# A change to a kernel

A Trainium2 kernel in raw Bass. Each change is traced through the code before it is run; then its result is given, and at the end why.

## The inputs

From the reference program:

~~~python
D_MODEL = 1024
BATCH = 1
SEQ = 512
DEPTH = 1
MEM_LEN = 256
HEAD_DIM = 64
NSA_HEADS = 16
NSA_KV_GROUPS = 4
NSA_HPG = NSA_HEADS // NSA_KV_GROUPS
CMP_LEN = 32
CMP_STRIDE = 16
CMP_HIDDEN = 256
SEL_BLOCK = 64
SEL_TOPK = 8
WINDOW = 512
Q_BLOCK = 128
ROPE_THETA = 500000.0
ROPE_DIM = HEAD_DIM // 4
RNN_WIDTH = D_MODEL
RNN_BLOCKS = 16
RNN_BLOCK_DIM = RNN_WIDTH // RNN_BLOCKS
CONV_WIDTH = 4
RGLRU_C = 8.0
XATTN_HEADS = 4
XATTN_WIDTH = XATTN_HEADS * HEAD_DIM
D_FF = 4 * D_MODEL
N_BRANCHES = 3
RMS_EPS = 1e-6
NSA_Q = NSA_HEADS * HEAD_DIM
NSA_KV = NSA_KV_GROUPS * HEAD_DIM
NSA_GATES = NSA_HEADS * 3
IN_WIDTHS = (NSA_Q, NSA_KV, NSA_KV, NSA_KV, NSA_KV, NSA_KV, NSA_KV, NSA_GATES,
             RNN_WIDTH, RNN_WIDTH, XATTN_WIDTH, N_BRANCHES * D_MODEL)
D_IN = sum(IN_WIDTHS)
DEPTH_2 = 2
SSM_WIDTH = 512
SSM_GROUP = 16
SSM_GROUPS = SSM_WIDTH // SSM_GROUP
SSM_STATE = 64
LOG_DT_MIN = math.log(1e-3)
LOG_DT_MAX = math.log(1e-1)
ATTN_HEADS = 8
D_FF_2 = 2816
def setup_inputs(seed=0):
    out = dict(first_inputs(seed))
    for name, value in second_inputs(seed + 1).items():
        if name != "x":
            out[name + "_2"] = value
    return out
def setup_inputs(seed=0):
    import zlib
    import numpy as np
    out = dict(_drawn_inputs(seed))
    spreads = {}
    factors = {'g_mix': 7.248,
     'cmp_pos_k': 8.0,
     'cmp_pos_v': 28.111,
     'b_rg_a': 8.0,
     'b_rg_i': 8.0,
     'g_mem': 8.0,
     'g_mlp': 2.957,
     'g_final': 2.69,
     'mod_b_2': 2.959,
     'norm_pre_2': 4.381,
     'norm_post_2': 5.799,
     'ssm_a_re_2': 64.0,
     'ssm_a_im_2': 12.371,
     'ssm_log_dt_2': 17.417,
     'ssm_b_re_2': 22.168,
     'ssm_b_im_2': 27.854,
     'ssm_c_re_2': 24.095,
     'ssm_c_im_2': 24.708}
    for name, (base, spread) in spreads.items():
        noise = np.random.default_rng([zlib.crc32(name.encode()), seed]).standard_normal(out[name].shape)
        drawn = base * np.exp(spread * noise) if base else spread * noise
        out[name] = __import__('jax').numpy.asarray(drawn.astype(out[name].dtype))
    for name, factor in factors.items():
        out[name] = (out[name] * factor).astype(out[name].dtype)
    return out
~~~

## The kernel

This version passes the check below. Parts that the changes do not touch are left out, as marked.

~~~python
import itertools
import math
from contextlib import ExitStack
import numpy as np
import concourse.bass as bass
from concourse import mybir
F32 = mybir.dt.float32
F32R = mybir.dt.float32r
BF16 = mybir.dt.bfloat16
ALU = mybir.AluOpType
ACT = mybir.ActivationFunctionType
AX = mybir.AxisListType
# ... lines 13 to 20 left out
def _cols(table, items):
    at = 0
    for name, n in items:
        table[name] = (at, n)
# ... lines 25 to 31 stand in the diff
                 ("fb", 16), ("are", 64), ("aim", 64), ("ldt", 64), ("pos_k", 16), ("pos_v", 16)])
class Done:
    def __init__(self, tag, sem, marks):
        self.tag, self.sem, self.n, self.marks = tag, sem, 0, marks
    def up(self, *names):
        self.n += 1
        for x in names:
            self.marks[x] = (self.tag, self.n)
        return self.sem, 1
    def note(self, *names):
        for x in names:
            self.marks[x] = (self.tag, self.n)
# ... lines 44 to 46 left out
    def __init__(self, name, srcs, kts, w, tok=False, n=512, nt=4, raw=False, ring=True, wide=False):
        self.name, self.srcs, self.kts, self.w, self.tok, self.n, self.raw = name, srcs, kts, w, tok, n, raw
# ... lines 49 to 71 left out
def plan(A, ssm_in, ssm_out):
    S = []
# ... lines 74 to 112 left out
    before = None
# ... lines 114 to 117 left out
        st.split = []
# ... lines 119 to 125 left out
        st.first = not st.raw and (before is None or before.raw)
        before = st
# ... lines 128 to 132 left out
def program(nc, A, out, marks_in):
    marks = {}
    ctx = ExitStack()
    with ctx:
        def sb(name, shape, dt=F32):
            return ctx.enter_context(nc.sbuf_tensor(name, shape, dt))
        def sem(name):
            return ctx.enter_context(nc.semaphore(name))
        TE, AC, DV, PO = [Done(x, sem(f"{x}_done"), marks) for x in ("pe", "act", "dve", "pool")]
        dones = {d.tag: d for d in (TE, AC, DV, PO)}
        def at(*name):
            if marks_in is None:
                return TE.sem, 1
            tag, n = marks_in[name]
            return dones[tag].sem, n
# ... lines 148 to 150 left out
        hT = sb("hT", [128, 8, 512])
        XH = sb("XH", [128, 8, 512], F32R)
        XL = sb("XL", [128, 8, 512], F32R)
        wslots = [sb(f"w{i}", [128, 2048]) for i in range(3)]
        whl = [(sb(f"wh{i}", [128, 2048], F32R), sb(f"wl{i}", [128, 2048], F32R)) for i in range(2)]
        with nc.sbuf_tensor("rows0", [128, 512], F32R) as rows0, nc.sbuf_tensor("rows1", [128, 512], F32R) as rows1, \
                nc.sbuf_tensor("pick", [128, 8, 128], F32R) as pick:
            pass
        mreg = sb("mreg", [128, 2304])
# ... lines 160 to 170 stand in the diff
        with nc.sbuf_tensor("HH", [128, 8, 512], F32R) as HH, nc.sbuf_tensor("HL", [128, 8, 512], F32R) as HL, \
                nc.sbuf_tensor("YT", [128, 8, 512], F32) as YT:
            pass
        with nc.sbuf_tensor("lower", [128, 4096], F32), nc.sbuf_tensor("GH", [128, 4, 512], F32R) as GH, \
                nc.sbuf_tensor("GL", [128, 4, 512], F32R) as GL:
            pass
        BIG = sb("BIG", [128, 16384])
        pall = ctx.enter_context(nc.psum_tensor("pb", [128, 8 * 512], F32))
        banks = [pall[:, 512 * i:512 * i + 512] for i in range(8)]
# ... lines 180 to 188 left out
        st_of, stages = plan(A, ssm_in, ssm_out)
        def c(name, a=0, b=None, rows=128):
            o, n = CF[name]
            return cf[0:rows, o + a:o + (n if b is None else b)]
# ... lines 193 to 195 left out
        def p(name, i=0, n=1, rows=128):
            o, _ = PR[name]
            return pr[0:rows, o + i:o + i + n]
# ... lines 199 to 204 left out
        def last_mm(name):
            return at("mm", st_of[name].o[-1][-1])
        def newc(i, n=8):
            return cols[:, 64 + i:64 + i + n]
# ... lines 209 to 240 left out
        memT = big(6144, 8, 256)
# ... lines 242 to 249 left out
        Y = YT[:, :, :]
# ... lines 251 to 289 left out
        def barrier(own, eng, i):
            own.note(("bar", i, own.tag))
            eng.wait_ge(*own.now())
            for d in dones.values():
                if d is not own and (marks_in is None or marks_in[("bar", i, d.tag)][1] > 0):
                    eng.wait_ge(*at("bar", i, d.tag))
# ... lines 296 to 354 left out
        def _(pe):
# ... lines 356 to 374 left out
            def tokens(s, x, k, t):
                if s.name[0] == "u":
                    return x[:, k, t::4]
                return x[:, k, t * 128:t * 128 + 128]
            def wide_gemm(s, xh, xl, xw):
                tiles = s.o[0] + s.o[1]
                for t, half in ((0, 0), (1, 0), (0, 1), (1, 1), (2, 1), (3, 1), (2, 0), (3, 0)):
                    o = tiles[t]
                    if (t, half) in ((0, 0), (0, 1)):
                        pe.wait_ge(*at("lo", s.b[half]))
                    first = half == (0, 0, 1, 1)[t]
# ... lines 386 to 399 stand in the diff
                        yield False
                    else:
                        x.then_inc(*TE.up(("mm", o), *([("split_free", s.split[0]), ("split_free", s.split[0] + 2)]
# ... lines 403 to 407 left out
            def gemm(s, xh, xl=None, xw=None):
# ... lines 409 to 411 left out
                kts, w, n = s.kts, s.w, s.n
                for g, b in enumerate(s.b):
                    if s.raw:
                        pe.wait_ge(w_landed[b % 3], 16 * (b // 3 + 1))
                        hi = wslots[b % 3]
# ... lines 417 to 428 stand in the diff
                                if s.raw:
                                    x = mm(dst, xh[:, k, t * 128:t * 128 + 128], hi[:, cs], start=k == 0, stop=fin)
                                else:
                                    th, tl = tokens(s, xh, k, t), tokens(s, xl, k, t)
# ... lines 433 to 435 left out
                            else:
                                dst, cs = banks[o % 2][0:s.m, 0:n], slice(k * w + t * 128, k * w + t * 128 + s.m)
# ... lines 438 to 450 left out
            def run(s, xh, xl=None, xw=None, after=None):
                for whole in gemm(s, xh, xl, xw):
                    if whole:
# ... lines 454 to 469 stand in the diff
                    pe.wait_ge(*at("rope_out", r - 2))
# ... lines 471 to 503 left out
                values(n - 1, units[n - 1])
# ... lines 505 to 511 stand in the diff
            def rope_after(first):
                count = [first]
                def after():
                    if count[0] > first:
                        rot(count[0] - 1, 512, (count[0] - 1) % 2)
                    count[0] += 1
# ... lines 518 to 571 left out
                    x = nc.tensor.transpose(banks[b][0:64, i * 128:(i + 1) * 128], PcS[:, 64 * i:64 * i + 64], c("ident"))
# ... lines 573 to 663 left out
            count = [0]
            def after_r():
                if count[0]:
                    gates(count[0] - 1)
                count[0] += 1
            run(st_of["r"], XH, XL, None, after_r)
# ... lines 670 to 676 stand in the diff
                next(job)
            pe.wait_ge(*at("ev", st_of["mv"].o[-1][-1]))
            attend([cross_unit(n) for n in range(16)], job)
            barrier(TE, pe, "cross")
# ... lines 681 to 687 left out
                x.then_inc(*TE.up(("xo", j)))
# ... lines 689 to 729 stand in the diff
                spread(("y", r), 512)
                if r != (1, 2):
                    h_sums(r)
            def ffn(l, f):
                r = (l, 2 * f)
                i = 2 * l + f
                pre(r)
                extra = ssm_build(l) if f == 0 else iter(())
                def after():
                    next(extra, None)
                for q in range(3):
                    run(st_of[("in", i, q)], XH, XL, xw(r) if q == 0 else None, after)
                    run(st_of[("out", i, q)], HH, HL, hw(i, q), after)
                post(r)
# ... lines 744 to 804 left out
                    x = nc.tensor.transpose(banks[7][:, j * 64:(j + 1) * 64], ty[:, 7 - j, :], c("ident")[0:64, 0:64])
# ... lines 806 to 833 left out
            def key_scores(l, n):
                pr, kb = n // 4, n % 4
                q0 = 128 * kb
                pair = [banks[2 + 2 * (n % 3) + par] for par in range(2)]
# ... lines 838 to 849 left out
            def key_values(l, n):
# ... lines 851 to 853 left out
                if kb == 0 and pr >= 2:
                    pe.wait_ge(*at("gl", l, "a", pr - 2))
                pe.wait_ge(*at("weights", l, n, 1))
                for par in range(2):
                    h = 2 * pr + par
# ... lines 859 to 864 stand in the diff
                pre(r)
                jobs = {"u": gemm(st_of[("u", l)], XH, XL, xw(r)), "f": gemm(st_of[("f", l)], XH, XL),
                        "v": gemm(st_of[("mv", l)], XH, XL)}
# ... lines 868 to 878 left out
                tiles = itertools.count()
                def turn_f():
# ... lines 881 to 887 left out
                    if tile == 8:
                        pe.wait_ge(*at("log_f", l))
# ... lines 890 to 896 stand in the diff
                    x = nc.tensor.transpose(banks[4][:, 8 * t:8 * t + 8], tmps[6][0:8, t * 128:(t + 1) * 128],
                                            c("ident")[0:8, 0:8])
                x.then_inc(*TE.up(("cum_turn", l)))
                run(st_of[("mk", l)], XH, XL)
                for what, n in FOX_STEPS:
# ... lines 902 to 905 left out
                    elif what == "t":
                        if n < 16:
                            key_scores(l, n)
# ... lines 909 to 915 stand in the diff
                ffn(l, 1)
        @block.scalar
        def _(act):
# ... lines 919 to 925 left out
            def hi(s, g):
# ... lines 927 to 943 left out
            def run(s, fn):
                for _ in evict(s, fn):
                    pass
            def nothing(at_, o, bank):
                pass
            def squares(r, src, n, wait=None):
                for k in range(8):
                    if wait is not None:
                        wait(k)
                    if k >= 4:
                        act.wait_ge(*at("sq_mm", r, k - 4))
                    actf(tmps[k % 4][:, 0:n], src(k), ACT.Square).then_inc(*AC.up(("sq", r, k)))
# ... lines 956 to 964 stand in the diff
                actf(dst[:, k, :], x, ACT.Copy).then_inc(*AC.up(("xh", r, k)))
            squares("mix", lambda k: hT[:, k, :], 512)
# ... lines 967 to 973 stand in the diff
                    actf(dst(j), bank[:, 0:dst(j).shape[-1]], ACT.Copy).then_inc(*AC.up(("ev", o)))
                return fn
            run(st_of["v"], copy_to(lambda j: V[:, j, :]))
            def g_out(t, o, bank):
                act.wait_ge(*at("mm", o))
                actf(tmps[6][0:48, :], bank[0:48, :], ACT.Copy).then_inc(*AC.up(("ev", o), ("g_raw",)))
            run(st_of["g"], g_out)
            def rope_in(first, scale):
                def fn(j, o, bank):
                    r = first + j
                    act.wait_ge(*at("mm", o))
                    if r >= 2:
                        act.wait_ge(*at("rope_out", r - 2))
                    actf(tmps[2 * (r % 2)][:, :], bank[:, :], ACT.Copy, scale=scale).then_inc(
                        *AC.up(("ev", o), ("rope_in", r)))
# ... lines 989 to 1152 left out
            barrier(AC, act, "cross")
            for j in range(8):
                act.wait_ge(*at("xo", j))
                actf(yx[:, j, :], banks[3 + j % 2][:, :], ACT.Copy).then_inc(*AC.up(("yx", j)))
            for _ in job:
                pass
# ... lines 1159 to 1171 stand in the diff
            for q in range(4):
                def up_out(j, o, bank):
# ... lines 1174 to 1178 left out
                    actf(tmps[j % 3][:, :], bank[:, :], ACT.Relu).then_inc(*AC.up(("ev", o), ("relu", q, j)))
                    if j >= 1:
                        h_high(("mlp", q), j - 1, tmps[3 + (j - 1) % 3], at("squared", q, j - 1))
                    if j == 7:
                        h_high(("mlp", q), 7, tmps[3 + 7 % 3], at("squared", q, 7))
# ... lines 1184 to 1220 stand in the diff
                w = [tmps[5][:, 32 * i:32 * i + 32] for i in range(12)]
                dt, th, T_, s1, s2 = w[1], w[2], w[4], w[7], w[8]
# ... lines 1223 to 1278 left out
            def ffn(l, f, before):
                r = (l, 2 * f)
                i = 2 * l + f
                pre(r, before)
                extra = ssm_build(l) if f == 0 else iter(())
                for q in range(3):
                    def in_out(at_, o, bank):
                        j = 2 * (at_ // 4) + at_ % 2
                        if at_ % 4 < 2:
                            act.wait_ge(*at("mm", o))
                            if j >= 4:
                                act.wait_ge(*at("hl", i, q, j - 4))
                            actf(tmps[j % 4][:, :], bank[:, :], ACT.Silu).then_inc(*AC.up(("ev", o), ("silu", i, q, j)))
                        else:
                            h_high((i, q), j, tmps[j % 4], at("gu", i, q, j))
                        next(extra, None)
                    if q > 0:
                        act.wait_ge(*last_mm(("out", i, q - 1)))
                    run(st_of[("in", i, q)], in_out)
                    def y_out(j, o, bank):
                        if q == 0:
                            act.wait_ge(*at("mm", o))
                            actf(Y[:, j, :], bank[:, :], ACT.Copy).then_inc(*AC.up(("ev", o), ("y0", i, j)))
                        if q == 2:
                            y_square(r, j, at("y_new", i, j))
# ... lines 1304 to 1311 stand in the diff
                    act.wait_ge(*at("mm", o))
                    if at_ == 0:
                        act.wait_ge(*at("ssm_tables", l))
                    actf(ut[:, :, at_, :], bank[:, :].rearrange("p (g n) -> p g n", g=32), ACT.Copy).then_inc(*AC.up(("ev", o)))
                def f_out(j, o, bank):
                    act.wait_ge(*at("mm", o))
                    actf(tmps[6][0:8, :], bank[0:8, :], ACT.Copy).then_inc(*AC.up(("ev", o), ("f_in", l)))
# ... lines 1319 to 1365 left out
                    def fn(j, o, bank):
                        act.wait_ge(*at("mm", o))
                        actf(dst[:, j, :], bank[:, :], ACT.Copy, scale=scale).then_inc(*AC.up(("ev", o)))
# ... lines 1369 to 1430 left out
        def _(dve):
# ... lines 1432 to 1438 left out
            def own():
                dve.wait_ge(*DV.now())
# ... lines 1441 to 1489 left out
            def lo(s, g):
                b, i = s.b[g], s.split[g]
                dve.wait_ge(*at("hi", b))
                h, low = whl[i % 2]
# ... lines 1494 to 1508 left out
            def run(s, fn=None):
                for whole in evict(s, fn):
# ... lines 1511 to 1532 stand in the diff
                dve.wait_ge(*at("rot", r))
# ... lines 1534 to 1536 left out
            def k_out(r):
                rope(r, 512, r % 2, c("ropeS"))
                dst = (ksd, kwd)[r // 2]
# ... lines 1540 to 1710 left out
            run(st_of["r"], r_out)
# ... lines 1712 to 1720 stand in the diff
            def m_out(at_, o, bank):
# ... lines 1722 to 1751 left out
            barrier(DV, dve, "cross")
# ... lines 1753 to 1755 left out
            def add_h(j, o, bank):
# ... lines 1757 to 1777 stand in the diff
                own()
                ts(gc, mc[:, 8:16], 1.0, None, ALU.add).then_inc(*DV.up())
# ... lines 1780 to 1797 stand in the diff
                ts(gc, mc[:, 16:24], res, None, ALU.mult).then_inc(*DV.up())
# ... lines 1799 to 1819 stand in the diff
                w = [tmps[5][:, 32 * i:32 * i + 32] for i in range(12)]
                def pw(i):
                    return tmps[5][:, 384 + 32 * i:416 + 32 * i] if i < 4 else tmps[6][:, 32 * i - 128:32 * i - 96]
                ar, dt, th, q, T_, em, rr, s1, s2, c1, t, d2 = w
                nre, nim, ai = w[3], w[1], w[2]
                AI = p("aim", 32 * l, 32)
                sg, nsg = c("sgn"), c("nsgn")
                def slot():
# ... lines 1828 to 1833 stand in the diff
                slot()
                yield
                own()
                ts(q, th, 1.0 / (2 * math.pi), 12582912.0, ALU.mult, ALU.add).then_inc(*DV.up())
# ... lines 1838 to 2033 left out
            def ffn(l, f):
                r = (l, 2 * f)
                i = 2 * l + f
                pre(r)
                extra = ssm_build(l) if f == 0 else iter(())
                for q in range(3):
                    def in_out(at_, o, bank):
                        j = 2 * (at_ // 4) + at_ % 2
                        if at_ % 4 >= 2:
                            dve.wait_ge(*at("mm", o))
                            dve.wait_ge(*at("silu", i, q, j))
                            tt(tmps[j % 4][:, :], tmps[j % 4][:, :], bank[:, :], ALU.mult).then_inc(
                                *DV.up(("gu", i, q, j), ("ev", o)))
                        next(extra, None)
                    def y_out(j, o, bank):
                        if q > 0:
                            dve.wait_ge(*at("mm", o))
                            tt(Y[:, j, :], Y[:, j, :], bank[:, :], ALU.add).then_inc(
                                *DV.up(("ev", o), *([("y_new", i, j)] if q == 2 else [])))
                        next(extra, None)
                    run(st_of[("in", i, q)], in_out)
                    run(st_of[("out", i, q)], y_out)
                for _ in extra:
                    pass
                post(r, 0.5)
# ... lines 2059 to 2120 left out
                    v.tensor_tensor_scan(tmps[5][0:8, :], c("one", rows=8).to_broadcast([8, 512]), banks[3][0:8, :], 0.0,
                                         ALU.mult, ALU.add).then_inc(*DV.up())
# ... lines 2123 to 2171 left out
        def _(pool):
# ... lines 2173 to 2175 left out
            def own():
                pool.wait_ge(*PO.now())
            def low(r, k, x, *free):
                for f in free:
                    pool.wait_ge(*f)
                pool.wait_ge(*at("xh", r, k))
                tt(XL[:, k, :], x, XH[:, k, :].bitcast(F32), ALU.subtract).then_inc(*PO.up(("xl", r, k)))
            def rope_c(r, n, t, C):
                pool.wait_ge(*at("rope_in", r))
                if r != "kc" and r >= 2:
                    pool.wait_ge(*at("rope_out", r - 2))
# ... lines 2187 to 2194 stand in the diff
            rope_c("kc", 124, 0, c("cmpC"))
            barrier(PO, pool, "cmp")
            pool.wait_ge(*last_mm("gr"))
            for x in ncolT:
                gp.memset(x.bitcast(F32), 0.0).then_inc(*PO.up(("ncol_zero",)))
# ... lines 2200 to 2213 left out
            def m_out(at_):
# ... lines 2215 to 2220 left out
                elif b == 2:
                    pool.wait_ge(*at("gated", at_))
                    own()
                    tt(ym[:, j, :], yrnn[:, j, :], qT[:, j, :], ALU.add).then_inc(*PO.up())
                    own()
                    tt(ym[:, j, :], ym[:, j, :], yx[:, j, :], ALU.add).then_inc(*PO.up(("ym", j)))
            barrier(PO, pool, "cross")
            for at_ in range(8, 24):
# ... lines 2229 to 2237 stand in the diff
                pool.wait_ge(*at("hh", *name, j))
                tt(HL[:, j, :], t[:, :], HH[:, j, :].bitcast(F32), ALU.subtract).then_inc(*PO.up(("hl", *name, j)))
            for q in range(4):
                for j in range(8):
                    pool.wait_ge(*at("relu", q, j))
                    own()
                    tt(tmps[3 + j % 3][:, :], tmps[j % 3][:, :], tmps[j % 3][:, :], ALU.mult).then_inc(
                        *PO.up(("squared", q, j)))
# ... lines 2246 to 2258 stand in the diff
                    own()
                    tt(tmps[4][:, :], tmps[4][:, :], tmps[j % 2][:, :], ALU.add).then_inc(
                        *PO.up(("y_add", r, j), *([("y_acc", r)] if j == 6 else [])))
            def ffn(l, f):
                r = (l, 2 * f)
                i = 2 * l + f
                for q, nk in enumerate((8, 8, 6)):
# ... lines 2266 to 2272 stand in the diff
                pool.wait_ge(*last_mm(("out", 2 * l, 2)))
                pool.wait_ge(*at("post", (l, 0), "dve"))
                own()
                for i in range(2):
                    gp.memset(S8[i].rearrange("p (g c) -> p g c", g=8)[:, :, 0:1], 0.0).then_inc(*PO.up(("ssm_zero", l)))
# ... lines 2278 to 2297 left out
                for j in range(8):
# ... lines 2299 to 2303 left out
                    tt(mg[:, j, :], ya[:, j, :], yb[:, j, :], ALU.add).then_inc(*PO.up(("mg", l, j)))
# ... lines 2305 to 2311 stand in the diff
def _consts():
    cf = np.zeros((128, NCF), np.float32)
    def put(name, v):
# ... lines 2315 to 2321 stand in the diff
    put("sgn", np.where(np.arange(128) < 64, 1.0, -1.0)[:, None])
    put("nsgn", np.where(np.arange(128) < 64, -1.0, 1.0)[:, None])
    inv = (1.0 / (np.float32(500000.0) ** (np.arange(0, 16, 2, dtype=np.float32) / np.float32(16)))).astype(np.float32)
    def rope(pos):
        ang = (pos.astype(np.float32)[:, None] * inv[None, :]).astype(np.float32)
        C = np.ones((128, len(pos)), np.float32)
        S = np.zeros((128, len(pos)), np.float32)
# ... lines 2329 to 2333 left out
    C, S = rope(np.arange(512))
    put("ropeC", C)
    put("ropeS", S)
    C, S = rope(np.arange(NCMP) * 16 + 31)
    put("cmpC", np.tile(C, (1, 4)))
    put("cmpS", np.tile(S, (1, 4)))
# ... lines 2340 to 2371 left out
def _layout(I):
# ... lines 2373 to 2376 left out
    def put(name, v, i=0):
        o, _ = PR[name]
        pr[0:v.shape[0], o + i:o + i + v.shape[1]] = v
# ... lines 2380 to 2424 left out
    mk = f("w_mem_kv")[0]
# ... lines 2426 to 2437 left out
    S = lambda fn: np.stack([fn(l) for l in range(2)])
# ... lines 2439 to 2477 left out
~~~

## The check

Each version is built for the chip and then run in the instruction-level simulator with its race detector on. The run must end, and the outputs must be finite and agree with the reference within bounds. A version can fail by a data race, a semaphore race, a deadlock, NaN or inf, wrong values, a read of memory that it has not written, or a refusal by the build. The simulator fills memory that was never written with NaN and refuses most reads of bytes that still belong to an earlier tile.

## Change 1, to the kernel above

~~~diff
--- before.py
+++ after.py
@@ -25,7 +25,7 @@
         at += n
     return at
 NCF = _cols(CF, [("ident", 128), ("ropeC", 512), ("ropeS", 512), ("rot", 128), ("cmpC", 124), ("cmpS", 124),
-                 ("padmax", 4), ("padscale", 4), ("cnt", 4), ("ones", 128), ("one", 1), ("mcol", 1), ("eps", 1), ("sgn", 1), ("nsgn", 1)])
+                 ("padmax", 4), ("padscale", 4), ("cnt", 4), ("one", 1), ("mcol", 1), ("eps", 1), ("sgn", 1), ("nsgn", 1)])
 NCB = _cols(CB, [("ident", 128), ("causal", 128), ("cmask", 256)])
 NPR = _cols(PR, [("g_mix", 8), ("g_mlp", 8), ("g_final", 8), ("g_mem", 8), ("conv_w", 32), ("conv_b", 8),
                  ("b_a", 8), ("b_i", 8), ("lam", 8), ("mod_b", 144), ("npre", 48), ("npost", 48), ("c", 8),
@@ -160,11 +160,10 @@
         mslots = [mreg[:, 768 * i:768 * i + 768] for i in range(2)]
         macc = mreg[:, 1536:2304]
         modc = [sb(f"modc{i}", [128, 24]) for i in range(6)]
-        tall = sb("tmps", [128, 7 * 512])
-        tmps = [tall[:, 512 * i:512 * i + 512] for i in range(7)]
-        with nc.sbuf_tensor("crow", [128, 512], F32R) as crow:
+        with nc.sbuf_tensor("tmps_low", [128, 7 * 512], F32), nc.sbuf_tensor("crow", [128, 512], F32R) as crow:
             pass
-        rst = sb("rst", [128, 512])
+        tall = sb("tmps", [128, 8 * 512])
+        tmps = [tall[:, 512 * i:512 * i + 512] for i in range(8)]
         rcol = sb("rcol", [128, 4])
         cols = sb("cols", [128, 400])
         st = sb("st", [128, 80])
@@ -386,14 +385,23 @@
                     if first and o >= 2:
                         pe.wait_ge(*at("ev", o - 2))
                     hi, lo = whl[s.split[half] % 2]
+                    early = xw is not None and first and t < 2
                     for k in range(4):
                         if xw is not None and t == 0:
-                            pe.wait_ge(*xw(4 * half + k))
+                            pe.wait_ge(*xw("h" if early else "l", 4 * half + k))
                         th, tl = tokens(s, xh, 4 * half + k, t), tokens(s, xl, 4 * half + k, t)
                         cs, dst, fin = slice(512 * k, 512 * k + 512), banks[o % 2][:, :], not first and k == 3
                         mm(dst, th, hi[:, cs], start=first and k == 0, stop=False)
-                        mm(dst, th, lo[:, cs], start=False, stop=False)
-                        x = mm(dst, tl, hi[:, cs], start=False, stop=fin)
+                        x = mm(dst, th, lo[:, cs], start=False, stop=False)
+                        if not early:
+                            x = mm(dst, tl, hi[:, cs], start=False, stop=fin)
+                    if early and t == 1:
+                        for t0 in range(2):
+                            for k in range(4):
+                                if t0 == 0:
+                                    pe.wait_ge(*xw("l", k))
+                                mm(banks[tiles[t0] % 2][:, :], tokens(s, xl, k, t0), hi[:, 512 * k:512 * k + 512], start=False,
+                                   stop=False)
                     if first:
                         if t == 3:
                             x.then_inc(*TE.up(("split_free", s.split[1])))
@@ -417,12 +425,33 @@
                     else:
                         pe.wait_ge(*at("lo", b))
                         hi, lo = whl[s.split[g] % 2]
+                    if xw is not None and g == 0 and not s.raw:
+                        o0, tiles = s.o[g][0], [(t, banks[o % 2][:, 0:n]) for t, o in enumerate(s.o[g])]
+                        for o in s.o[g]:
+                            if o >= 2:
+                                pe.wait_ge(*at("ev", o - 2))
+                        for k in range(kts):
+                            pe.wait_ge(*xw("h", k))
+                            for t, dst in tiles:
+                                cs = slice(k * w + t * 128, k * w + t * 128 + 128)
+                                mm(dst, hi[:, cs], xh[:, k, :], start=k == 0, stop=False)
+                                mm(dst, lo[:, cs], xh[:, k, :], start=False, stop=False)
+                        for t, dst in tiles:
+                            yield False
+                            yield False
+                            for k in range(kts):
+                                pe.wait_ge(*xw("l", k))
+                                cs = slice(k * w + t * 128, k * w + t * 128 + 128)
+                                x = mm(dst, hi[:, cs], xl[:, k, :], start=False, stop=k == kts - 1)
+                            x.then_inc(*TE.up(("mm", o0 + t), *([("split_free", s.split[g])] if t else [])))
+                            yield True
+                        continue
                     for t, o in enumerate(s.o[g]):
                         if o >= 2:
                             pe.wait_ge(*at("ev", o - 2))
                         for k in range(kts):
                             if xw is not None and g == 0 and t == 0:
-                                pe.wait_ge(*xw(k))
+                                pe.wait_ge(*xw("h", k))
                             fin = k == kts - 1
                             if s.tok:
                                 dst, cs = banks[o % 2][:, 0:w], slice(k * w, (k + 1) * w)
@@ -454,16 +483,21 @@
                         if after is not None:
                             after()
                         tick()
+            def token_sums(bank, squares, n, first, last):
+                for i in range(n // 128):
+                    x = mm(bank[:, i:i + 1], squares[:, i * 128:(i + 1) * 128], c("mcol"), start=first and i == 0,
+                           stop=last and i == n // 128 - 1, skip_group_check=True)
+                return x
             def square_sums(r, n):
                 for k in range(8):
                     pe.wait_ge(*at("sq", r, k))
-                    for i in range(n // 128):
-                        x = mm(banks[3][:, i:i + 1], tmps[k % 4][:, i * 128:(i + 1) * 128], c("mcol"),
-                               start=k == 0 and i == 0, stop=k == 7 and i == n // 128 - 1, skip_group_check=True)
-                    x.then_inc(*TE.up(("sq_mm", r, k)))
+                    token_sums(banks[3], tmps[k % 4], n, k == 0, k == 7).then_inc(*TE.up(("sq_mm", r, k)))
             def spread(r, n):
-                pe.wait_ge(*at("diag", r))
-                mm(banks[4][:, 0:n], c("ones"), tmps[4][:, 0:n], start=True, stop=True).then_inc(*TE.up(("spread", r)))
+                pe.wait_ge(*at("inverse", r))
+                for i in range(n // 128):
+                    x = mm(banks[4][:, i * 128:(i + 1) * 128], rcol[:, i:i + 1].to_broadcast([128, 128]), c("ident"), start=True,
+                           stop=True)
+                x.then_inc(*TE.up(("spread", r)))
             def rot(r, n, b):
                 pe.wait_ge(*at("rope_in", r))
                 if r >= 2:
@@ -505,7 +539,7 @@
             square_sums("mix", 512)
             spread("mix", 512)
             def xw(r):
-                return lambda k: at("xl", r, k)
+                return lambda part, k: at("x" + part, r, k)
             run(st_of["v"], XH, XL, xw("mix"))
             run(st_of["g"], XH, XL)
             rots = []
@@ -670,7 +704,7 @@
             gates(7)
             square_sums("mem", 256)
             spread("mem", 256)
-            run(st_of["mk"], memT, None, lambda k: at("mem_n", k))
+            run(st_of["mk"], memT, None, lambda part, k: at("mem_n", k))
             run(st_of["mv"], memT)
             job = gemm(st_of["m"], XH, XL)
             for _ in range(6):
@@ -689,41 +723,34 @@
             for whole in job:
                 if whole:
                     tick()
-            run(st_of["o"], XH, XL, xw("merge"))
-            barrier(TE, pe, "o")
-            square_sums("mlp", 512)
+            def sums_after(r):
+                tile = itertools.count()
+                def after():
+                    j = next(tile)
+                    for k in ([j - 1] if j else []) + ([7] if j == 7 else []):
+                        pe.wait_ge(*at("sq", r, k))
+                        token_sums(banks[3], tmps[k % 4], 512, k == 0, k == 7).then_inc(*TE.up(("sq_mm", r, k)))
+                return after
+            run(st_of["o"], XH, XL, xw("merge"), sums_after("mlp"))
             spread("mlp", 512)
             def hw(*name):
-                return lambda k: at("hl", *name, k)
+                return lambda part, k: at("h" + part, *name, k)
             for q in range(4):
                 run(st_of[("up", q)], XH, XL, xw("mlp") if q == 0 else None)
-                run(st_of[("dn", q)], HH, HL, hw("mlp", q))
-            barrier(TE, pe, "mlp")
-            square_sums("final", 512)
+                run(st_of[("dn", q)], HH, HL, hw("mlp", q), sums_after("final") if q == 3 else None)
             spread("final", 512)
             while ticks <= 192:
                 tick()
-            barrier(TE, pe, "final")
             def y_sums(r):
                 pe.wait_ge(*at("y_acc", r))
-                for i in range(4):
-                    x = mm(banks[3][:, i:i + 1], tmps[4][:, i * 128:(i + 1) * 128], c("mcol"), start=i == 0, stop=False,
-                           skip_group_check=True)
+                token_sums(banks[3], tmps[4], 512, True, False)
                 pe.wait_ge(*at("y_sq", r, 7))
-                for i in range(4):
-                    x = mm(banks[3][:, i:i + 1], tmps[2][:, i * 128:(i + 1) * 128], c("mcol"), start=False, stop=i == 3,
-                           skip_group_check=True)
-                x.then_inc(*TE.up(("sq_mm", ("y", r), 7)))
+                token_sums(banks[3], tmps[2], 512, False, True).then_inc(*TE.up(("sq_mm", ("y", r), 7)))
             def h_sums(r):
-                for k in range(4):
-                    pe.wait_ge(*at("h_pair", r, k))
-                    for i in range(4):
-                        x = mm(banks[5][:, i:i + 1], tmps[2 * (k % 2)][:, i * 128:(i + 1) * 128], c("mcol"),
-                               start=k == 0 and i == 0, stop=k == 3 and i == 3, skip_group_check=True)
-                    x.then_inc(*TE.up(("h_sum", r, k)))
+                for k in range(8):
+                    pe.wait_ge(*at("h_sq", r, k))
+                    token_sums(banks[5], tmps[k % 4], 512, k == 0, k == 7).then_inc(*TE.up(("h_sum", r, k)))
             def pre(r):
-                if r == (0, 0):
-                    square_sums(("pre", r), 512)
                 spread(("pre", r), 512)
             def post(r):
                 y_sums(r)
@@ -859,6 +886,7 @@
                     x = mm(fox_bank(l, pr)[64 * par:64 * par + 64, 128 * kb:512], Vt[:, kb, h * 64:h * 64 + 64],
                            tmps[2 * (n % 2) + par][:, 128 * kb:512], start=kb == 0, stop=kb == 3)
                 x.then_inc(*TE.up(("key_values", l, n)))
+            h_sums("final")
             for l in range(2):
                 ffn(l, 0)
                 r = (l, 1)
@@ -890,7 +918,7 @@
                         for t in range(4):
                             x = nc.tensor.transpose(banks[3][0:8, t * 128:(t + 1) * 128], newc(8 * t, 8), c("ident"))
                         x.then_inc(*TE.up(("f_turn", l)))
-                run(st_of[("glu", l)], GH, GL, lambda k: at("gl", l, "y", k), turn_f)
+                run(st_of[("glu", l)], GH, GL, lambda part, k: at("g" + part, l, "y", k), turn_f)
                 run(st_of[("mq", l)], XH, XL)
                 pe.wait_ge(*at("cum", l))
                 for t in range(4):
@@ -909,7 +937,7 @@
                         if 1 <= n < 17:
                             key_values(l, n - 1)
                 pe.wait_ge(*at("gl", l, "a", 2))
-                run(st_of[("ao", l)], GH, GL, lambda k: at("gl", l, "a", k))
+                run(st_of[("ao", l)], GH, GL, lambda part, k: at("g" + part, l, "a", k))
                 run(st_of[("mg", l)], XH, XL)
                 run(st_of[("mo", l)], XH, XL, xw(("mg", l)))
                 post(r)
@@ -956,9 +984,17 @@
             def root(r, n, bank=3, done=None):
                 act.wait_ge(*(done or at("sq_mm", r, 7)))
                 actf(rcol[:, 0:n // 128], banks[bank][:, 0:n // 128], ACT.Sqrt, bias=c("eps")).then_inc(*AC.up(("root", r)))
-                act.wait_ge(*at("spread", r))
-                act.wait_ge(*at("rst_old", r))
-                actf(rst[:, 0:n], banks[4][:, 0:n], ACT.Copy).then_inc(*AC.up(("rst", r)))
+            def first_root():
+                actf(newc(200, 1), c("eps"), ACT.Sqrt).then_inc(*AC.up())
+            def square_out(r):
+                def fn(j, o, bank):
+                    if j == 0:
+                        first_root()
+                    act.wait_ge(*at("ev", o))
+                    if j >= 4:
+                        act.wait_ge(*at("sq_mm", r, j - 4))
+                    actf(tmps[j % 4][:, :], hT[:, j, :], ACT.Square).then_inc(*AC.up(("sq", r, j)))
+                return fn
             def high(r, k, x, dst, *free):
                 for f in free:
                     act.wait_ge(*f)
@@ -967,7 +1003,7 @@
             root("mix", 512)
             for k in range(8):
                 act.wait_ge(*at("nrm", "mix", k))
-                high("mix", k, tmps[k % 4][:, :], XH)
+                high("mix", k, tmps[k][:, :], XH)
             def copy_to(dst):
                 def fn(j, o, bank):
                     act.wait_ge(*at("mm", o))
@@ -1159,13 +1195,11 @@
             for k in range(8):
                 act.wait_ge(*at("ym", k))
                 high("merge", k, ym[:, k, :], XH, last_mm("m"))
-            run(st_of["o"], nothing)
-            barrier(AC, act, "o")
-            squares("mlp", lambda k: hT[:, k, :], 512)
+            run(st_of["o"], square_out("mlp"))
             root("mlp", 512)
             for k in range(8):
                 act.wait_ge(*at("nrm", "mlp", k))
-                high("mlp", k, tmps[k % 4][:, :], XH, last_mm("o"))
+                high("mlp", k, tmps[k][:, :], XH, last_mm("o"))
             def h_high(name, j, t, wait):
                 act.wait_ge(*wait)
                 actf(HH[:, j, :], t[:, :], ACT.Copy).then_inc(*AC.up(("hh", *name, j)))
@@ -1184,37 +1218,33 @@
                 if q > 0:
                     act.wait_ge(*last_mm(("dn", q - 1)))
                 run(st_of[("up", q)], up_out)
-                run(st_of[("dn", q)], nothing)
-            barrier(AC, act, "mlp")
-            squares("final", lambda k: hT[:, k, :], 512)
+                run(st_of[("dn", q)], square_out("final") if q == 3 else nothing)
             root("final", 512)
-            barrier(AC, act, "final")
             def pre(r, before):
                 mc = modc[3 * r[0] + r[1]]
-                if r == (0, 0):
-                    squares(("pre", r), lambda k: hT[:, k, :], 512)
-                    root(("pre", r), 512)
-                else:
-                    root(("pre", r), 512, 5, at("h_sum", before, 3))
+                root(("pre", r), 512, 5, at("h_sum", before, 7))
                 act.wait_ge(*last_mm({(0, 0): ("up", 3), (1, 0): ("in", 1, 2), (0, 2): ("mo", 0), (1, 2): ("mo", 1),
                                       (0, 1): ("in", 0, 2), (1, 1): ("in", 2, 2)}[r]))
                 for k in range(8):
                     act.wait_ge(*at("nrm", r, k))
-                    actf(XH[:, k, :], tmps[k % 3][:, :], ACT.Identity, bias=mc[:, k:k + 1]).then_inc(*AC.up(("xh", r, k)))
+                    actf(XH[:, k, :], tmps[k][:, :], ACT.Identity, bias=mc[:, k:k + 1]).then_inc(*AC.up(("xh", r, k)))
             def y_square(r, j, wait):
                 t = tmps[4] if j == 0 else tmps[2] if j == 7 else tmps[j % 2]
+                if j == 0:
+                    first_root()
                 act.wait_ge(*wait)
                 if 3 <= j < 7:
                     act.wait_ge(*at("y_add", r, j - 2))
                 actf(t[:, :], Y[:, j, :], ACT.Square).then_inc(*AC.up(("y_sq", r, j)))
             def post(r):
                 root(("y", r), 512)
-                if r == (1, 2):
-                    return
+                if r != (1, 2):
+                    h_squares(r)
+            def h_squares(r):
                 for k in range(8):
                     act.wait_ge(*at("h_new", r, k))
                     if k >= 4:
-                        act.wait_ge(*at("h_sum", r, 0 if k < 6 else 1))
+                        act.wait_ge(*at("h_sum", r, k - 4))
                     actf(tmps[k % 4][:, :], hT[:, k, :], ACT.Square).then_inc(*AC.up(("h_sq", r, k)))
             def ssm_build(l):
                 n = 0
@@ -1304,8 +1334,9 @@
                         next(extra, None)
                     run(st_of[("out", i, q)], y_out)
                 post(r)
+            h_squares("final")
             for l in range(2):
-                ffn(l, 0, (l - 1, 2))
+                ffn(l, 0, (0, 2) if l else "final")
                 r = (l, 1)
                 pre(r, (l, 0))
                 def u_out(at_, o, bank):
@@ -1511,22 +1542,28 @@
                     if whole:
                         tick()
             def rms(r, n):
-                DV.note(("rst_old", r))
                 m = n // 128
                 dve.wait_ge(*at("root", r))
-                v.reciprocal(rcol[:, 0:m], rcol[:, 0:m]).then_inc(*DV.up())
-                own()
-                tt(tmps[4][:, 0:n].rearrange("p (a b) -> p a b", a=m), c("ident").unsqueeze(1).to_broadcast([128, m, 128]),
-                   rcol[:, 0:m].unsqueeze(2).to_broadcast([128, m, 128]), ALU.mult).then_inc(*DV.up(("diag", r)))
-            def norm(r, g):
-                dve.wait_ge(*at("rst", r))
-                for k in range(8):
-                    if k >= 4:
-                        dve.wait_ge(*at("xl", r, k - 4))
-                    stt(out=tmps[k % 4][:, :], in0=hT[:, k, :], scalar=p(g, k), in1=rst[:, :], op0=ALU.mult,
-                        op1=ALU.mult).then_inc(*DV.up(("nrm", r, k)))
-            rms("mix", 512)
-            norm("mix", "g_mix")
+                v.reciprocal(rcol[:, 0:m], rcol[:, 0:m]).then_inc(*DV.up(("inverse", r)))
+                dve.wait_ge(*at("spread", r))
+            def feed(r, gain, low, order):
+                own()
+                for x, k in order:
+                    if x == "h":
+                        stt(out=tmps[k][:, :], in0=hT[:, k, :], scalar=gain(k), in1=banks[4][:, :], op0=ALU.mult,
+                            op1=ALU.mult).then_inc(*DV.up(("nrm", r, k)))
+                    else:
+                        dve.wait_ge(*at("xh", r, k))
+                        low(k)
+            HIGH_FIRST = [("h", k) for k in range(8)] + [("l", k) for k in range(8)]
+            HALF_FIRST = [("h", k) for k in range(4)] + [x for k in range(4) for x in (("l", k), ("h", k + 4))] + [
+                ("l", k) for k in range(4, 8)]
+            def norm(r, g, order):
+                def low(k):
+                    tt(XL[:, k, :], tmps[k][:, :], XH[:, k, :].bitcast(F32), ALU.subtract).then_inc(*DV.up(("xl", r, k)))
+                rms(r, 512)
+                feed(r, lambda k: p(g, k), low, order)
+            norm("mix", "g_mix", HALF_FIRST)
             run(st_of["v"])
             run(st_of["g"])
             def rope(r, n, b, S):
@@ -1712,9 +1749,8 @@
             rnn_scan(7)
             lo(st_of["m"], 0)
             rms("mem", 256)
-            dve.wait_ge(*at("rst", "mem"))
             for k in range(8):
-                stt(out=memT[:, k, :], in0=memT[:, k, :], scalar=p("g_mem", k), in1=rst[:, 0:256], op0=ALU.mult,
+                stt(out=memT[:, k, :], in0=memT[:, k, :], scalar=p("g_mem", k), in1=banks[4][:, 0:256], op0=ALU.mult,
                     op1=ALU.mult).then_inc(*DV.up(("mem_n", k)))
             run(st_of["mk"])
             run(st_of["mv"])
@@ -1757,21 +1793,16 @@
                 dve.wait_ge(*at("mm", o))
                 tt(hT[:, j, :], hT[:, j, :], bank[:, :], ALU.add).then_inc(*DV.up(("ev", o)))
             run(st_of["o"], add_h)
-            barrier(DV, dve, "o")
-            rms("mlp", 512)
-            norm("mlp", "g_mlp")
+            norm("mlp", "g_mlp", HIGH_FIRST)
             for q in range(4):
                 run(st_of[("up", q)])
                 run(st_of[("dn", q)], add_h)
-            barrier(DV, dve, "mlp")
             rms("final", 512)
-            dve.wait_ge(*at("rst", "final"))
             for k in range(8):
-                stt(out=hT[:, k, :], in0=hT[:, k, :], scalar=p("g_final", k), in1=rst[:, :], op0=ALU.mult,
-                    op1=ALU.mult).then_inc(*DV.up())
+                stt(out=hT[:, k, :], in0=hT[:, k, :], scalar=p("g_final", k), in1=banks[4][:, :], op0=ALU.mult,
+                    op1=ALU.mult).then_inc(*DV.up(("h_new", "final", k)))
             while ticks <= 192:
                 tick()
-            barrier(DV, dve, "final")
             def pre(r):
                 idx = 3 * r[0] + r[1]
                 mc, gc = modc[idx], newc(160)
@@ -1780,18 +1811,10 @@
                 own()
                 tt(gc, gc, p("npre", idx * 8, 8), ALU.mult).then_inc(*DV.up())
                 rms(("pre", r), 512)
-                dve.wait_ge(*at("rst", ("pre", r)))
                 def low(k):
-                    dve.wait_ge(*at("xh", r, k))
-                    stt(out=XL[:, k, :], in0=tmps[k % 3][:, :], scalar=mc[:, k:k + 1], in1=XH[:, k, :].bitcast(F32),
+                    stt(out=XL[:, k, :], in0=tmps[k][:, :], scalar=mc[:, k:k + 1], in1=XH[:, k, :].bitcast(F32),
                         op0=ALU.add, op1=ALU.subtract).then_inc(*DV.up(("xl", r, k)))
-                for k in range(8):
-                    own()
-                    stt(out=tmps[k % 3][:, :], in0=hT[:, k, :], scalar=gc[:, k:k + 1], in1=rst[:, :], op0=ALU.mult,
-                        op1=ALU.mult).then_inc(*DV.up(("nrm", r, k)))
-                    if k:
-                        low(k - 1)
-                low(7)
+                feed(r, lambda k: gc[:, k:k + 1], low, HALF_FIRST if r[1] == 1 else HIGH_FIRST)
             def post(r, res):
                 idx = 3 * r[0] + r[1]
                 mc, gc = modc[idx], newc(168)
@@ -1799,21 +1822,14 @@
                 own()
                 tt(gc, gc, p("npost", idx * 8, 8), ALU.mult).then_inc(*DV.up())
                 rms(("y", r), 512)
-                dve.wait_ge(*at("rst", ("y", r)))
-                def pair(k):
-                    a, b = tmps[2 * (k % 2)], tmps[2 * (k % 2) + 1]
-                    dve.wait_ge(*at("h_sq", r, 2 * k + 1))
-                    tt(a[:, :], a[:, :], b[:, :], ALU.add).then_inc(*DV.up(("h_pair", r, k)))
-                for k in range(8):
-                    stt(out=Y[:, k, :], in0=Y[:, k, :], scalar=gc[:, k:k + 1], in1=rst[:, :], op0=ALU.mult,
-                        op1=ALU.mult).then_inc(*DV.up(("y_scaled", r, k)))
-                    if k % 2 or k == 7:
-                        own()
-                        tt(hT[:, k, :], hT[:, k, :], Y[:, k, :], ALU.add).then_inc(*DV.up(("h_new", r, k)))
-                    if r != (1, 2) and k in (2, 4, 6):
-                        pair(k // 2 - 1)
-                if r != (1, 2):
-                    pair(3)
+                own()
+                for k in range(9):
+                    if k < 8:
+                        stt(out=Y[:, k, :], in0=Y[:, k, :], scalar=gc[:, k:k + 1], in1=banks[4][:, :], op0=ALU.mult,
+                            op1=ALU.mult).then_inc(*DV.up(("y_scaled", r, k)))
+                    if k > 0:
+                        dve.wait_ge(*at("y_scaled", r, k - 1))
+                        tt(hT[:, k - 1, :], hT[:, k - 1, :], Y[:, k - 1, :], ALU.add).then_inc(*DV.up(("h_new", r, k - 1)))
                 DV.note(("post", r, "dve"))
             def ssm_build(l):
                 n = 0
@@ -1828,6 +1844,7 @@
                     nonlocal n
                     n += 1
                 v.memset(mt1[:, 0:512], 0.0).then_inc(*DV.up(("zeros", l)))
+                own()
                 ts(ar, p("are", 32 * l, 32), -1e-4, None, ALU.min).then_inc(*DV.up())
                 dve.wait_ge(*at("sin_dt", l))
                 tt(th, AI, dt, ALU.mult).then_inc(*DV.up())
@@ -2187,8 +2204,6 @@
                 tt(tmps[t + 1][:, 0:n], tmps[t][:, 0:n], C, ALU.mult).then_inc(*PO.up(("rope_c", r)))
             gp.memset(kcd[:, :, :], 0.0).then_inc(*PO.up())
             gp.memset(Vcd[:, :, :], 0.0).then_inc(*PO.up(("cmp_zero",)))
-            for k in range(8):
-                low("mix", k, tmps[k % 4][:, :])
             for r in range(12):
                 rope_c(r, 512, 2 * (r % 2), c("ropeC"))
             barrier(PO, pool, "proj")
@@ -2229,9 +2244,6 @@
                 m_out(at_)
             for k in range(8):
                 low("merge", k, ym[:, k, :])
-            barrier(PO, pool, "o")
-            for k in range(8):
-                low("mlp", k, tmps[k % 4][:, :])
             def h_low(name, j, t, *free):
                 for f in free:
                     pool.wait_ge(*f)
@@ -2246,13 +2258,6 @@
                     if j >= 1:
                         h_low(("mlp", q), j - 1, tmps[3 + (j - 1) % 3])
                 h_low(("mlp", q), 7, tmps[3 + 7 % 3])
-            barrier(PO, pool, "mlp")
-            barrier(PO, pool, "final")
-            def post(r):
-                for k in (0, 2, 4, 6):
-                    pool.wait_ge(*at("y_scaled", r, k))
-                    tt(hT[:, k, :], hT[:, k, :], Y[:, k, :], ALU.add).then_inc(*PO.up(("h_new", r, k)))
-                PO.note(("post", r, "pool"))
             def y_adds(r):
                 for j in range(1, 7):
                     pool.wait_ge(*at("y_sq", r, j))
@@ -2266,7 +2271,6 @@
                     for j in range(nk):
                         h_low((i, q), j, tmps[j % 4])
                 y_adds(r)
-                post(r)
             for l in range(2):
                 ffn(l, 0)
                 r = (l, 1)
@@ -2305,7 +2309,6 @@
                 for k in range(8):
                     low(("mg", l), k, mg[:, k, :])
                 y_adds(r)
-                post(r)
                 ffn(l, 1)
             PO.note(("bar", "end", "pool"))
     return marks
@@ -2315,7 +2318,6 @@
         o, n = CF[name]
         cf[:, o:o + n] = v
     put("ident", np.eye(128))
-    put("ones", 1.0)
     put("mcol", 1.0 / 1024)
     put("eps", EPS)
     put("one", 1.0)
~~~

### Trace

1. Hunks in order.
 - CF loses `ones` (128 columns); its `put` goes too.
 - `tmps` grows to 8 slots. `rst` goes. `crow` now overlays the eighth slot.
 - `wide_gemm` starts tiles 0 and 1 from the high parts and adds the low parts later.
 - `gemm` gains a two-phase branch for `g == 0` with `xw`, non-raw (banks 0 and 1).
 - `token_sums` is factored out. `spread` multiplies a broadcast `rcol` by `ident` into bank 4.
 - `xw`, `hw` and the lambdas take a part, `h` or `l`.
 - `o` and the last `dn` interleave square sums in bank 3. Barriers `o`, `mlp` and `final` go.
 - `h_sums` takes eight squares in bank 5; `h_sums("final")` is added.
 - ACT: `first_root` writes `newc(200, 1)`; `square_out`, `h_squares`; inputs move to `tmps[k]`.
 - DVE: `rms` waits for `spread`; `feed` makes both `nrm` and `xl`; `post` does all the `hT` adds; an `own()` is added in `ssm_build`.
 - Pool: `low` for mix and mlp, and `post`, go.

2. Space. Before: 7·512·4 = 14336 bytes for `tall` plus 2048 for `rst`. After: 8·512·4 = 16384. The sum is unchanged and CF shrinks by 512 bytes. `crow` was over `rst`; it now sits after a 7·512 placeholder, hence over `tmps[7]`. Its users are left out. No space fault.

3. `spread`. Stationary `rcol[:, i:i+1].to_broadcast([128, 128])`, moving `c("ident")`: out[m, n] = Σk rcol[k]·ident[k, n] = rcol[n], the old value from ones and diag. For i = 0..3 the columns are 0–127 up to 384–511. Each start clears the bank's bits, as the Trainium skill's PSUM page says, but not the data, and no group is added to after a later start. Values hold. `rcol` is written by `reciprocal`, marked `inverse`, and PE waits for that. The next `root` write of `rcol` waits for a PE mark later than `spread`, and the tensor-engine page states that matmuls complete in program order. Closed.

4. Bank 4 is now read directly by DVE: `in1=banks[4][:, :]` with `in0` in SBUF, so one PSUM input per instruction, which the PSUM page allows. Could PE write bank 4 again early? After mix, PE needs `xl` 7, which follows `nrm` 7. For mem, `mk` needs all eight `mem_n`. For post, the next spread needs a later DVE `inverse`. For final, any ticks of PE's `while` loop would run beside the reads. The tick bank is left out; the old ACT copy of bank 4 would have been read beside those same ticks. No failure shown.

5. `wide_gemm`. At (0,0), k = 0..3 wait `xh`, with th·hi and th·lo. At (1,0) the same into the other bank, then t0 = 0, 1 add tl·hi with half 0's `hi`, waiting `xl` 0..3. At (0,1), `first` is false: wait `xl` 4..7, all three products, stop at k = 3. Tiles 2 and 3 start at half 1 and are not early. Every product occurs once. `HALF_FIRST` gives l0..l3 before l4..l7; DVE's `low` waits `xh`, which waits only an earlier `nrm`. No cycle.

6. New `gemm` branch. Does `v` (a token stage) enter it? Its matmul has no token form, and with four tiles the wait for `ev` of o−2 would come before that tile was made, a deadlock. The dispatch lines are left out. `HALF_FIRST` is used exactly for mix and `r[1] == 1`, whose first consumers are `v` and `u`, and its half order only serves `wide_gemm`. So `v` appears to be wide.

7. For two tiles: wait `ev(o0-2)` and `ev(o0-1)`, then hi·xh and lo·xh for k = 0..7 in banks 0 and 1, then hi·xl with stop at the last k. Both tiles' columns `k*w + t*128` cover w = 256. `mm` for o0 and o0+1, and `split_free` on t = 1, are marked once. `ev(o0-1)` belongs to the preceding stage, which does not need this one. Closed for w = 256. Do `glu` and `ao`, with four k tiles, use w = 512? Four tiles would make the ev wait circular. Their stage lines are left out, so this stays an open risk. The mark `gh` is likewise made in unseen lines.

8. `o` with sums. After tile j, PE waits `sq(j-1)`, and at j = 7 also `sq(7)`. ACT's `sq(j)` waits `ev` from DVE's `add_h`, which needs `mm` j, already issued. ACT j = 4 waits `sq_mm` 0, issued after tile 1. Tile 7 makes `sq_mm` 6 and 7. There is no circular wait. Squares go to `tmps[j % 4]`, with `sq_mm(j-4)` guarding reuse. Bank 3 was last read by ACT's `yx` copies, earlier on ACT than `sq`. Closed.

9. Barrier `mlp` removed. ACT writes HH for the first `in` at q = 0 with no `last_mm` wait. Is `dn` 3 still reading? `root("final")` waits `sq_mm` 7, which PE issues after the last `dn` matmul. HL follows `hh`. During `dn` 3, `square_out` overwrites `tmps[3]`, which Pool read for HL; its wait on `ev` follows a tile that consumed all `hl`. Closed.

10. `tmps` in `feed`. Slots 0..7 are written after `root`, which follows the PE sums. ACT reads slot k for `xh`; DVE reads it after that. Relu or Silu overwrites after `mm`, which needed all `xl`. `ssm_build` now reuses `tmps[5]` after `nrm` 5: ACT enters it only after an `mm` wait, and DVE has the new `own()`. Before `pre((l,1))` refills slots 5 and 6, DVE waits ACT's `root`, later on ACT than the build. Closed.

11. Barrier `final` removed. `h_new` final 0..7 come from DVE; ACT squares after each, with `h_sum(k-4)` for k ≥ 4; PE sums in bank 5 after its ticks; `root` waits `h_sum` 7. `modc` is read by ACT only after a DVE `nrm`, later than DVE's ticks. Who writes `modc` is left out, but only PE and DVE loops call `tick` in print. Closed on the printed lines.

12. `post`. At k = 0 the loop scales Y0; at k = 1 it scales Y1, waits `y_scaled` 0 and adds h0; at k = 8 it adds h7. All eight `h_new` exist. ACT's `h_squares` writes `tmps[0..3]` after `sq_mm(("y", r), 7)`, by when Pool's adds and PE's reads are done. Pool's remaining wait names `("post", (l, 0), "dve")`, still noted. An unseen wait on the removed pool mark cannot be excluded.

13. `first_root` writes `cols[:, 264]`, inside 400 columns. Printed uses reach 224–239. ACT alone touches it in print. Closed on the printed lines.

14. Weighing. No printed line fails. The riskiest new access is DVE reading bank 4 in place of `rst`, closed by `dve.wait_ge(*at("spread", r))` and by PE's later need for marks DVE makes after those reads. The main residue is a stage with more than two tiles in the new branch. A pass is forecast.

Verdict before the run: it passes the check (chance of passing: 71 in 100).

### Result

The version failed with a data race.

~~~text
PsumBankConflict: PSUM bank conflict (core 0): Activation READ(pb) and the earlier PE WRITE(pb) both use PSUM bank 1, partitions 0-31, and nothing orders them: the earlier instruction is PE instruction #7405 and engine Activation is only synchronized with PE instructions through #7401.
Prior Instruction I-9721 :  PE Matmult out=[dt.float32@pb_set+512:[[4096, 128], [1, 512]]] in=[dt.float32r@GH_set:[[2048, 128], [1, 512]], dt.float32r@wl0_set+128:[[2048, 128], [1, 128]]] start_tensor_calc=False stop_tensor_calc=False tile_size=(128, 128) tile_position=(0, 0) 
Current Instruction I-20527 : ACT Activation wait:S[pe_done]>=800 out=[dt.float32r@GH_set+1536:[[2048, 128], [1, 512]]] in=[dt.float32@pb_set+512:[[4096, 128], [1, 512]], 0, 1, 0] func=ActivationFunctionType.Copy  update:S[act_done]++1
~~~

## Trying a fix

PE matmul #7405 writes bank 1 from `GH`, k = 0, with low weights at offset 128: tile t = 1 of `ao` in the new branch. ACT's Copy, waiting `pe_done>=800`, still reads bank 1 to make `GH[:, 3, :]`; it is ordered only after PE #7401. Counting hi and lo for t = 0 and 1 gives #7402 to #7405, so #7401 is likely the last `key_values` matmul. Printed waits let pair `pr` reuse the bank of `pr - 2`, so pair 2 likely sits in bank 0 and pair 3 in bank 1. `pe.wait_ge(*at("gl", l, "a", 2))` frees only the former. Tile 0 used to wait low part 3 before tile 1 began; `for t, dst in tiles:` inside the k loop removed that cover. The repair must free each bank before `ao`'s first write to it. The wait before `ao` is the place, since other users of the branch lack this handover in print.

~~~diff
--- before.py
+++ after.py
@@ -937,5 +937,5 @@
                         if 1 <= n < 17:
                             key_values(l, n - 1)
-                pe.wait_ge(*at("gl", l, "a", 2))
+                pe.wait_ge(*at("gl", l, "a", 3))
                 run(st_of[("ao", l)], GH, GL, lambda part, k: at("g" + part, l, "a", k))
                 run(st_of[("mg", l)], XH, XL)
~~~

Low part 3 is made from `GH[:, 3, :]`, so its mark follows ACT's Copy and likely the last read of bank 1; it likely follows part 2 on the same engine too. The old tile 0 already needed it before its mark, so no new cycle should arise. No memory or count changes. The main risk is a second race or wrong value later, hidden because the run stopped here, such as a left-out wait around the removed barriers. Chance of passing: 80 in 100.

The patched version passed the check.

The pass confirms that waiting for `gl` 3 before `ao` orders the tile after the copy; no chip ran it. The patch cures the fault but adds order: tile 0 waits too, though likely only tile 1 needs it. `ao` so gives up starting on its early high parts. PE issues its matmuls in order and the k loop alternates the tiles, so a wait placed before tile 1's first matmul would let only tile 0's two matmuls of k = 0 go ahead. To keep tile 0's overlap, its whole high phase would have to be issued before that wait, and tile 1's high phase after it. The message itself shows that the copy into `GH[:, 3, :]` reads bank 1. That pair 2 sits in bank 0, that part 3's low value also reads bank 1, and what #7401 is rest on left-out lines.

## Why change 1 failed

The rule is that a stage may write a quadrant of a PSUM bank only after every earlier access to it by another engine has finished, whatever input chunks the stage holds. In the earlier loop, tile 0's waits for all four `gl` parts came before tile 1's first write, and so protected the second bank without naming it.

A chip would be harmed (not run). The Trainium skill's PSUM page makes a TensorE write beside a ScalarE read of one bank and quadrant a collision, and the `start` matmul overwrites unread output.

The trace in hindsight. Step 7 went wrong. It closed two-tile stages with the waits for `ev(o0-2)` and `ev(o0-1)`, assuming that `ev` is all that guards banks 0 and 1. It never asked who else uses those banks before `ao`.

The printed code gave the warning: `key_scores` fills banks 2 to 7, `key_values` waits for `gl` of `pr - 2`, and the line before the `ao` run waits for `gl` 2, not 3.

Step 7's other worry, more than two tiles, is answered by the runs: the message shows `ao` in the branch, and the patched version passed, so no stage sent there stops on the `ev` waits. Whether `glu` takes the branch rests on left-out lines. Step 14 named bank 4 and the tile count as the main risks, and so missed bank 1. Its statement that no printed line fails was false: the printed wait for `gl` 2 was too weak for the new branch. The unseen Pool wait feared in step 12 stopped no run.

To carry over. When a loop interchange makes a matmul stage open its second PSUM bank earlier, list every earlier user of that bank and find the wait that now precedes the first write. Waits per input chunk on the first tile may also have been guarding the second tile's bank.
